# A change to a kernel

A Trainium2 kernel in raw Bass. Each change is traced through the code before it is run; then its result is given, and at the end why.

## The inputs

From the reference program:

~~~python
D_MODEL = 1024
BATCH = 1
SEQ = 1024
DEPTH = 2
GRID_W = 64
CTX_LEN = 256
BRANCH = 256
MIX_WIDTH = 4 * BRANCH
CONV_K = 3
ATT_HEADS = 4
ATT_KV_HEADS = 2
HEAD_DIM = 64
ROPE_THETA = 10000.0
Q_BLOCK = 128
HG_HEADS = 4
HG_DK = BRANCH // HG_HEADS
HG_DV = BRANCH // HG_HEADS
HG_CHUNK = 64
FN_GROUPS = 4
FN_DIM = BRANCH // FN_GROUPS
EPS = 1e-6
IN_SPLITS = (256, 256, 256, 256,
             256, 128, 128, 256,
             256, 256, 256, 256, 256,
             256, 256)
IN_COLS = 3584
DEPTH_2 = 1
N_ATTN_HEADS = 16
QK_NOPE_DIM = 64
QK_ROPE_DIM = 32
V_HEAD_DIM = 64
Q_LORA_RANK = 384
KV_LORA_RANK = 256
ATTN_SCALE = (QK_NOPE_DIM + QK_ROPE_DIM) ** -0.5
N_SSD_HEADS = 16
SSD_HEAD_DIM = 64
SSD_GROUPS = 2
HEADS_PER_GROUP = N_SSD_HEADS // SSD_GROUPS
SSD_STATE = 128
SSD_CONV = 5
SSD_CHUNK = 128
D_INNER = N_SSD_HEADS * SSD_HEAD_DIM
GN = SSD_GROUPS * SSD_STATE
XBC_WIDTH = D_INNER + 2 * GN
ATTN_WIDTH = N_ATTN_HEADS * V_HEAD_DIM
D_FF = 2816
FFN_CONV = 3
def setup_inputs(seed=0):
    out = dict(first_inputs(seed))
    for name, value in second_inputs(seed + 1).items():
        if name != "x":
            out[name + "_2"] = value
    return out
def setup_inputs(seed=0):
    import zlib
    import numpy as np
    out = dict(_drawn_inputs(seed))
    spreads = {}
    factors = {'ctx': 8.0,
     'c_ctx': 6.066,
     'q_norm_g': 8.0,
     'k_norm_g': 8.0,
     'hgrn_lb': 5.538,
     'hgrn_norm_g': 3.657,
     'ctx_2': 3.024,
     'q_norm_2': 8.0,
     'ssd_conv_b_2': 5.704,
     'ssd_d_2': 7.409,
     'ffn_conv_b_2': 8.0}
    for name, (base, spread) in spreads.items():
        noise = np.random.default_rng([zlib.crc32(name.encode()), seed]).standard_normal(out[name].shape)
        drawn = base * np.exp(spread * noise) if base else spread * noise
        out[name] = __import__('jax').numpy.asarray(drawn.astype(out[name].dtype))
    for name, factor in factors.items():
        out[name] = (out[name] * factor).astype(out[name].dtype)
    return out
~~~

## The kernel

This version passes the check below. Parts that the changes do not touch are left out, as marked.

~~~python
import numpy as np
import concourse.bass as bass
import concourse.mybir as mybir
from contextlib import ExitStack
from concourse.alu_op_type import AluOpType as ALU
ACT = mybir.ActivationFunctionType
AX = mybir.AxisListType
F32 = mybir.dt.float32
U32 = mybir.dt.uint32
F32R = mybir.dt.float32r
P = 128
D = 1024
KD = D // P
CTX, LAT = 256, 1024
T = CTX + LAT
NT, CT_, = T // P, CTX // P
# ... lines 17 to 19 left out
HALF = 512
# ... lines 21 to 24 left out
QL, KVL, RD, NOPE = 384, 256, 32, 64
# ... lines 26 to 38 left out
A_B = A_A + NT * D * 4
A_R = A_B + NT * D * 4
A_C = A_R + 77 * 1024
# ... lines 42 to 46 left out
    def at(self, name, shape, offset, dt=F32):
        self.n += 1
        return self.nc.alloc_sbuf_tensor_at(f"{name}_{self.n}", shape, dt, offset=self.base + offset)
    def sems(self, *names):
        self.n += 1
        return [self.nc.alloc_semaphore(f"{n}_{self.n}") for n in names]
# ... lines 53 to 67 left out
        self.k, self.chunks, self.limit, self.then = k, chunks, limit, then
        self.ring = [k.at(f"w{i}", [P, KD * HALF], A_W + i * W_BYTES) for i in range(W_SLOTS)]
# ... lines 70 to 76 left out
        first = self.taken
# ... lines 78 to 98 left out
        src = self.chunks[c][0]
# ... lines 100 to 170 left out
        self.first, self.n_moves = KD, n_moves
# ... lines 172 to 182 left out
    def place(self, j):
        return self.source(j) if j < 8 else self.bt[:, j - 8, :] if j < 10 else self.ct[:, j - 10, :]
# ... lines 185 to 191 left out
    def bank(self, m):
        return self.k.ps[:, 6 + m % 2, :]
# ... lines 194 to 283 left out
def project_split(k, jobs, *rooms, moves=(), beside=None, banks=8):
    nc, ws, ps = k.nc, k.ws, k.ps
    NX, NW = 2, 3
# ... lines 287 to 323 left out
    def place(name, shape):
        for room in rooms:
            if room.o + int(np.prod(shape[1:])) * 4 <= room.end:
                return room(name, shape, F32R)
        assert False, name
# ... lines 329 to 343 left out
    def landed(engine, n, upto=99):
# ... lines 345 to 444 left out
    nc, ws, ps, d = k.nc, k.ws, k.ps, k.d
    mods, nt = k.mods, len(tiles)
    lay, rows = Layout(k, A_R, A_C), Layout(k, A_B, A_R)
# ... lines 448 to 458 left out
    def bank(n, half):
        return 4 + 2 * (n % 2) + half
# ... lines 461 to 480 left out
            def out(n):
                t, s = tiles[n]["t"], tiles[n]["stream"]
                dve.wait_ge(transposed, 2 * n + 2)
                for q in range(4):
                    kk = 4 + q
                    ins = dve.tensor_scalar(xt[:, kk, t * P:(t + 1) * P], ps[:, bank(n, 1), q * P:(q + 1) * P],
                                            cols[:, 1, kk, s:s + 1], cols[:, 0, kk, s:s + 1], ALU.mult, ALU.add)
                ins.then_inc(evac_dve, 1)
# ... lines 489 to 512 left out
            def out(n):
                t, s = tiles[n]["t"], tiles[n]["stream"]
                act.wait_ge(transposed, 2 * n + 1)
                for kk in range(4):
                    ins = act.activation(xt[:, kk, t * P:(t + 1) * P], ps[:, bank(n, 0), kk * P:(kk + 1) * P], ACT.Identity,
                                         bias=cols[:, 0, kk, s:s + 1], scale=cols[:, 1, kk, s:s + 1])
                ins.then_inc(evac_act, 1)
# ... lines 520 to 560 left out
class Heads(Beside):
    NH, NQ, HALVES = 6, 4, ((0, 5), (5, 10))
    def __init__(self, k, layer, qkv, qt, kt, v, lay, first):
        self.k, self.layer, self.qkv, self.qt, self.kt, self.v, self.first = k, layer, qkv, qt, kt, v, first
        NH = self.NH
# ... lines 566 to 691 left out
def recurrence(k, qk, a, v, o, sums, outputs, lay, mods=None):
    nc, ps, d = k.nc, k.ps, k.d
# ... lines 694 to 697 left out
    first = want.index(True)
# ... lines 699 to 958 left out
    nc, ps, d = k.nc, k.ps, k.d
    gain = lay("gain", [P, 2])
    moved, gain_in, mean_done, rooted, inverted, scaled, transposed, evacuated = sems = k.sems(
        "moved", "gain_in", "mean_done", "rooted", "inverted", "scaled", "transposed", "evacuated")
# ... lines 963 to 1018 left out
    lay = Layout(k, A_R, A_C)
# ... lines 1020 to 1025 left out
    rows = [k.at(f"qkv{i}", [P, NT // 2, HALF], yt + 4 * i * T * 4) for i in range(2)]
# ... lines 1027 to 1030 left out
    project_split(k, [tm(HALF, lambda s, n: qkv(n), "copy", all_tiles),
                      fm(BR, lambda c: YT[:, 2 + c, :], "silu", ALL_BLOCKS),
                      dict(fm(HALF, lambda s: gate[:, s % 2, :], "copy", ALL_BLOCKS), second="times_silu",
                           free=lambda engine: heads.free(engine, 0)),
                      dict(fm(HALF, lambda s: u[:, s % 2, :], "copy", ALL_BLOCKS), second="times",
                           free=lambda engine: heads.free(engine, 1))], Layout(k, lay.o, A_C), beside=heads, banks=6)
# ... lines 1037 to 1042 left out
    lay = Layout(k, A_R, A_C)
# ... lines 1044 to 1048 left out
    lay = Layout(k, A_R + 2 * T * 4, A_C)
    fourier(k, fu, YT, ctx_out, lay, [(done_rows[:, 0:2, :], YT[:, 0:2, :])])
    lay = Layout(k, A_R, A_C)
# ... lines 1052 to 1061 left out
                      tm(BR, lambda s, n: v[:, n, :], "copy", all_tiles)],
                  Layout(k, A_B, A_B + 4 * T * 4), Layout(k, lay.o, A_C), beside=gates)
    lay = Layout(k, rest, A_C)
# ... lines 1065 to 1071 left out
    nc, ps, d = k.nc, k.ps, k.d
# ... lines 1073 to 1132 left out
            def out(t):
                dve.wait_ge(transposed, t + 1)
                for c in range(2):
                    dve.tensor_scalar(ckvT[:, c, t * P:(t + 1) * P], ps[:, 2 * (t % 2) + 1, c * P:(c + 1) * P],
                                      gkv[:, c:c + 1], None, ALU.mult)
                dve.tensor_copy(krT[0:RD, t * P:(t + 1) * P], ps[0:RD, 2 * (t % 2) + 1, 2 * P:3 * P]).then_inc(out_dve, 1)
# ... lines 1139 to 1178 left out
    nc, ps, d = k.nc, k.ps, k.d
# ... lines 1180 to 1184 left out
    ready, copied, swapped, turned, first_half, second_half = sems = k.sems(
        "products_ready", "plain_copied", "swapped", "turned", "first_half", "second_half")
# ... lines 1187 to 1235 left out
class PairProjections:
    def __init__(self, k, n, cqT, ckvT, krT, qr, Q, V, wts):
        self.k, self.n = k, n
        self.cqT, self.ckvT, self.krT, self.qr, self.Q, self.V, self.wts = cqT, ckvT, krT, qr, Q, V, wts
        self.sems = k.sems("pair_weights_in0", "pair_weights_in1", "pair_products", "queries_out", "values_out", "rope_placed")
# ... lines 1241 to 1243 left out
        self.kh, self.kl, self.k_high, self.k_low, self.q_high, self.q_low = kh, kl, k_high, k_low, q_high, q_low
        self.pv_done, self.pairs_scored, self.pairs_summed = pv_done, pairs_scored, pairs_summed
# ... lines 1246 to 1252 left out
    def wait_out(self, engine, p, g):
        if g < 3:
            engine.wait_ge(self.k_low, 3 * p + g + 1)
        elif g < 5:
            engine.wait_ge(self.q_out, 2 * p + g - 2)
        else:
            engine.wait_ge(self.v_out, 3 * p + g - 4)
    def products(self, pe, p, g, bank):
        ps, ckvT, cqT = self.k.ps, self.ckvT, self.cqT
# ... lines 1262 to 1280 left out
        ps, Q = self.k.ps, self.Q
# ... lines 1282 to 1302 left out
    def keys_low(self, dve, p, g, bank):
        ps, (t0, tn) = self.k.ps, ALL_BLOCKS[g]
        dve.wait_ge(self.k_high, 3 * p + g + 1)
        for odd in range(2):
            rows, cols = slice(64 * odd, 64 * odd + 64), slice(t0, t0 + tn)
# ... lines 1308 to 1310 left out
    def place_rope(self, pool, p):
        h, Q, qr = 2 * p, self.Q, self.qr
# ... lines 1313 to 1317 left out
class Decays(Beside):
    def __init__(self, k, dt, w_end, tot, eac, acT, lay):
        self.k, self.dt, self.w_end, self.tot, self.eac, self.acT, self.first = k, dt, w_end, tot, eac, acT, 1
# ... lines 1321 to 1323 left out
        self.ones = lay("ones", [P, P])
# ... lines 1325 to 1331 left out
        for dst, src in ((self.bias, d["ssd_dt_bias_2"]), (self.alog, d["ssd_a_log_2"])):
# ... lines 1333 to 1336 left out
    def totals(self):
# ... lines 1338 to 1397 left out
        ps = self.k.ps
# ... lines 1399 to 1418 left out
def ssd_scan(k, xs, bt, ct, btm, dt, acT, tri, w_end, tot, eac, y, skip, lay, lay2, room):
    nc, ps, d = k.nc, k.ps, k.d
    NLT = LAT // P
# ... lines 1422 to 1424 left out
    U = NT
    xw = [[room(f"xw{w}{i}", [P, D]) for i in range(2)] for w in range(2)]
    S = [[room(f"s{w}{i}", [P, D]) for i in range(2)] for w in range(2)]
# ... lines 1428 to 1435 left out
     placed, z_ready, exped, w_ready, diag_done, y_out) = sems = k.sems(
# ... lines 1437 to 1467 left out
    with nc.Block() as block:
# ... lines 1469 to 1600 left out
        def _(dve):
# ... lines 1602 to 1610 left out
            def add(t, g, what, done=off_added):
# ... lines 1612 to 1614 left out
                else:
                    first = min(t, NLT - 1 - t)
# ... lines 1617 to 1672 left out
        def _(act):
            def place(i, m):
                src = acT[:, i, :]
                if m == 0 and i >= 2:
                    act.wait_ge(z_ready, 8 * (i - 1))
                ins = act.activation(R[i % 2][:, m, :], src, ACT.Identity, bias=sel[:, 8 + m:9 + m], scale=sel[:, m:m + 1])
                if m < 4:
                    ins = act.activation(L[i % 2][:, m, :], src, ACT.Identity, bias=sel[:, 20 + m:21 + m],
                                         scale=sel[:, 16 + m:17 + m])
                if m == 7:
                    ins.then_inc(placed, 1)
# ... lines 1684 to 1698 left out
def ffn_up(k, XT, G, rooms):
    nc, ps, d, ws = k.nc, k.ps, k.d, k.ws
    NX, NW, NB = 3, 2, LAT // HALF
    NPASS = KF // 2
    def place(name, shape, dt=F32):
        for room in rooms:
            if room.o + (int(np.prod(shape[1:])) * 4 + 31) // 32 * 32 <= room.end:
                return room(name, shape, dt)
        assert False, name
# ... lines 1708 to 1714 left out
    PER = NB * (KD - 1) + 4 * NB
# ... lines 1716 to 1727 left out
    with nc.Block() as block:
# ... lines 1729 to 1772 left out
        def _(act):
# ... lines 1774 to 1783 left out
            for x in range(NPASS * KD * NB):
# ... lines 1785 to 1789 left out
                if b == 0:
# ... lines 1791 to 1793 left out
                    act.copy(wh[w % NW][:, :], ws.tile(chunks[jj])[:, kk, :]).then_inc(w_high, 1)
# ... lines 1795 to 1851 left out
def fourier(k, fu, yt, ctx_out, lay, moves):
    nc, ps, d, ws = k.nc, k.ps, k.d, k.ws
    M = LAT // 2
    NM = M // P
# ... lines 1856 to 1860 left out
    both = [[lay(f"sum{i}", [P, 257]), lay(f"difference{i}", [P, 257])] for i in range(2)]
# ... lines 1862 to 1865 left out
    items = ([("ctx", t) for t in range(CT_)] if ctx_out else []) + [("lat", j) for j in range(NM)]
# ... lines 1867 to 1984 left out
class Modulations:
# ... lines 1986 to 1989 left out
        self.one = k.at("one", [1, 2], A_C + P * 4 + 128)
        self.ready = {}
    def begin(self, first, last, bank, lay, col=0):
        k, ws = self.k, self.k.ws
        self.first, self.last, self.bank, self.col = first, last, bank, slice(col, col + P)
# ... lines 1995 to 2003 left out
    def bias_of(self, i):
# ... lines 2005 to 2007 left out
        src = (d["b_mod"][0:1, :], d["b_mod"][1:2, :], d["b_mod_2"][0:1, :])[which]
# ... lines 2009 to 2015 left out
        bank = self.bank(j)
# ... lines 2017 to 2040 left out
    def finish(self, act):
        n = self.last - self.first
        for j in range(2):
            act.wait_ge(self.stored[j], 16 * ((n - j + 1) // 2))
# ... lines 2045 to 2059 left out
        self.places = dict(tmp=[y[:, i, :] for i in range(3)], x=[y[:, 3 + i, :] for i in range(3)], trash=self.z[2][:, :])
# ... lines 2061 to 2065 left out
        self.sems = self.sems + self.z_in
# ... lines 2067 to 2161 left out
def project_normalize(k, y, kt, tiles, sizes, xt, mod_cols, gain, lay, gates, post=None, pre=None, stored=None, beside=None):
    nc, ps, d, ws = k.nc, k.ps, k.d, k.ws
    NX, NW, NS, NB = 3, 2, 3, 3
    PER = 4
# ... lines 2166 to 2169 left out
    groups, at = [], nf
# ... lines 2171 to 2177 left out
    for g, mine in enumerate(groups):
        chunks = list(ws.take(n_chunks))
        for kk in range(kt):
            last = kk == kt - 1
            ws.count += len(mine) if last else 1
            steps.append(dict(g=g, kk=kk, chunk=chunks[kk // PER], t0=tiles[mine[0]]["yt"] * P, tn=P * len(mine),
                              last=last, after=ws.count))
# ... lines 2185 to 2191 left out
    S = len(steps)
    xh, xl = ([lay(f"x_{p}{i}", [P, most], F32R) for i in range(NX)] for p in ("high", "low"))
    wh, wl = ([lay(f"w_{p}{i}", [P, D], F32R) for i in range(NW)] for p in ("high", "low"))
    places = beside.places if beside else {}
# ... lines 2196 to 2207 left out
    sems = k.sems("rows_in", "cols_in", "squared", "rooted", "dve_chain", "scaled", "transposed", "evac_act", "evac_dve",
                  "gate_ready", "x_high", "x_low", "w_high", "w_low", "drained_act", "drained_dve", "gated", "squares_spent")
# ... lines 2210 to 2212 left out
    sems = sems + x_in
    if stored is None:
        stored = k.sems(*[f"sum_stored{i}" for i in range(NS)])
        sems = sems + stored
# ... lines 2217 to 2251 left out
    before = [list(range(nf))] + groups
    with nc.Block() as block:
# ... lines 2254 to 2324 left out
                    step_ready[n, "sum"] = link(dve.tensor_tensor(x[:, :], tmp[(n - nf) % NB][:, :], x[:, :], ALU.add))
# ... lines 2326 to 2397 left out
        def _(act):
# ... lines 2399 to 2482 left out
            for i, s in enumerate(steps):
# ... lines 2484 to 2491 left out
                act.copy(wh[i % NW][:, :], ws.tile(s["chunk"])[:, s["kk"] % PER, :]).then_inc(w_high, 1)
# ... lines 2493 to 2557 left out
                sp.dma_start(xs[n % NS][:, :], tiles[n]["src"]).then_inc(x_in[n % NS], 16)
# ... lines 2559 to 2583 left out
        self.k, self.LB, self.a, self.key, self.first = k, layer > 0, a, key, first
        self.e = [lay(f"e{i}", [P, T]) for i in range(2)]
        self.ones = lay("ones", [P, 1])
# ... lines 2587 to 2693 left out
class Scan:
    def __init__(self, k, direction, qk, a, outputs, lay):
# ... lines 2696 to 2705 left out
        self.S = [lay(f"s{n}{i}", [P, 2, HD]) for i in range(2)]
# ... lines 2707 to 2709 left out
        self.bank, self.keys_bank = 2 * direction, 4 + direction
        (self.masks_in, self.zeroed, self.subbed, self.x_exped, self.x_scaled, self.exped, self.ke_scaled, self.qe_scaled,
         self.products, self.masked, self.ke_t, self.ket_out, self.s_ready, self.state_out, self.o_ready, self.o_out
         ) = self.sems = k.sems(*[s + n for s in (
             "masks_in", "zeroed", "subtracted", "x_exped", "x_scaled", "exped", "ke_scaled", "qe_scaled",
             "level_products", "masked", "ke_turned", "ket_out", "state_products", "state_out", "o_ready", "o_out")])
    def tile(self, tensor, u):
        t = self.order[u]
        return tensor[:, :, t * P:(t + 1) * P]
    def of_tile(self, tensor, u):
        return tensor[:, self.order[u], :, :]
    def factors(self, u, h):
        first = self.qk[:, self.direction, self.order[u], :, :]
        return bass.AP(first.tensor, first.offset, [first.ap[0], [2 * h, P // h], [NT * 2 * P + h, 2], [1, h]])
    def halves(self, view, h):
        r = view.rearrange("p c (n s h) -> p c n s h", s=2, h=h)
        return [r[:, :, :, i, :] for i in range(2)]
def latent_attention(k, out, lay, scale, pairs):
    nc, ps = k.nc, k.ps
    NPT, NSB, PART = 6, 3, 2 * P
    kh = [[lay(f"k_high{i}{s}", [P, T], F32R) for s in range(2)] for i in range(2)]
    kl = [[lay(f"k_low{i}{s}", [P, T], F32R) for s in range(2)] for i in range(2)]
    qh = [[lay(f"q_high{i}{s}", [P, HALF], F32R) for s in range(2)] for i in range(2)]
    ql = [[lay(f"q_low{i}{s}", [P, HALF], F32R) for s in range(2)] for i in range(2)]
    mx = [lay(f"mx{i}", [P, 2 * HALF // P], F32R) for i in range(2)]
    ones = lay("ones", [P, HD])
# ... lines 2736 to 2792 stand in the diff
    with nc.Block() as block:
        @block.sync
        def _(sp):
            for u in range(U):
                if u % 2 == 0 and u // 2 + 1 < pairs.n and u:
                    pairs.load(sp, u // 2 + 1, u // 2 + 2)
                for s in range(2):
                    sp.wait_ge(maxed, 2 * NQ * u + NQ * (s + 1))
                    sp.wait_ge(q_low, 2 * u + s + 1)
                    for j in range(NQ):
                        sp.dma_start(qh[u % 2][s][ROW[s]:ROW[s] + 1, j * P:(j + 1) * P].bitcast(F32),
                                     mx[u % 2][:, NQ * s + j:NQ * s + j + 1].bitcast(F32)).then_inc(row_set[u % 2][s], 16)
                if u == 0:
                    k.ws.load_until(sp, k.ws.taken)
        @block.gpsimd
        def _(pool):
            def constant_rows(i, s):
                a, b = (64, 96) if s == 0 else (0, 64)
# ... lines 2811 to 2823 stand in the diff
                    for s in range(2):
                        a, m = acc[u % 2][s][:, :], tile_no(u, i, s)
                        pool.wait_ge(exped, m + 1)
                        if i > 1:
# ... lines 2828 to 2862 stand in the diff
                    pe.wait_ge(row_set[u % 2][s], row_sets(u))
                wait_ring(pe, u, i, s)
                o, keys = ps[:, bank(u, i, s), :], slice(i * P, (i + 1) * P)
                (a, b), (a1, b1) = ROWS[s], ROWS_MAX[s]
                high, low = kh[u // 2 % 2][s], kl[u // 2 % 2][s]
                pe.matmul(o, high[a1:b1, keys], qh[u % 2][s][a1:b1, :], start=True, stop=False)
                pe.matmul(o, high[a:b, keys], ql[u % 2][s][a:b, :], start=False, stop=False)
                pe.matmul(o, low[a:b, keys], qh[u % 2][s][a:b, :], start=False, stop=True).then_inc(st_ready, 1)
            def group(p, g):
                wait_ring(pe, "group", p, g)
                pairs.products(pe, p, g, bank("group", p, g))
            def pv(u, i):
                pe.wait_ge(exped, tile_no(u, i, 1) + 1)
                if i == 0:
                    pe.wait_ge(pairs.v_out, 3 * (u // 2) + 3)
                    if u >= 2:
                        pe.wait_ge(normed, u - 1)
                for c in range(0, HALF, PART):
                    for s in range(2):
                        mm = pe.matmul(ps[s * HD:(s + 1) * HD, 6 + u % 2, c:c + PART], pairs.V[u // 2 % 2][:, i, s * HD:(s + 1) * HD],
                                       pt[tile_no(u, i, s) % NPT][:, c:c + PART], start=(i == 0 and c == 0),
# ... lines 2884 to 2890 stand in the diff
                        mm = pe.matmul(ps[s * HD:(s + 1) * HD, bank("sum", u), c:c + PART], ones[:, :],
                                       acc[u % 2][s][:, c:c + PART], start=(c == 0), stop=True, skip_group_check=True)
                mm.then_inc(summed, 1)
            for g in range(4):
                group(0, g)
            for r in range(2 * NQ):
                row_scores(0, r)
# ... lines 2898 to 2909 stand in the diff
                    if i == 2 and u:
                        sums(u - 1)
            for b in (len(STEPS) - 2, len(STEPS) - 1):
                pv(*STEPS[b])
            sums(U - 1)
        @block.scalar
        def _(act):
            def queries_high(u, s):
                a, b = ROWS[s]
                if u >= 2:
                    act.wait_ge(st_ready, tile_no(u - 2, KEYS - 1, 1) + 1)
                    act.wait_ge(q_low, 2 * (u - 2) + s + 1)
# ... lines 2922 to 2930 stand in the diff
                pairs.evacuate(act, 0, g, bank("group", 0, g))
            for u in range(U):
                for i in range(KEYS):
                    for s in range(2):
                        m = tile_no(u, i, s)
                        act.wait_ge(st_ready, m + 1)
                        if m >= NPT:
                            uu, ii = STEPS[(m - NPT) // 2]
                            act.wait_ge(pv_done, KEYS * uu + ii + 1)
# ... lines 2940 to 3017 stand in the diff
    NPT, NSB, PART = 6, 3, 2 * P
    k_all = [lay(f"k_low_high{i}", [P, T], F32R) for i in range(2)]
    k_one = [lay(f"k_high_one{i}", [P, T], F32R) for i in range(2)]
    q_two = [[lay(f"q_high_twice{i}{s}", [P, HALF], F32R) for s in range(2)] for i in range(2)]
    q_row = [[lay(f"q_low_row{i}{s}", [P, HALF], F32R) for s in range(2)] for i in range(2)]
    mx = [lay(f"mx{i}", [P, 2 * HALF // P], F32R) for i in range(2)]
    ones = lay("ones", [P, HD])
    rooms = Rooms(lay2, lay)
    pt = [kt.rearrange("p g t -> p (g t)")[:, i * HALF:(i + 1) * HALF] for i in range(5)]
    pt += [rooms(f"pt{i}", [P, HALF])[:, :] for i in range(NPT - len(pt))]
    acc = [[rooms(f"acc{i}{s}", [P, HALF]) for s in range(2)] for i in range(2)]
    rec = [rooms(f"rec{i}", [P, HALF]) for i in range(2)]
    (k_high, k_low, k_both, q_high, q_low, set_, s_ready, maxed, st_ready, exped, pv_done, added, late_done,
     totals, summed, copied, inverted, gated, normed) = sems = k.sems(
        "k_high", "k_low", "k_both", "q_high", "q_low", "ones_set", "row_scores", "row_maxed",
        "scores", "probs", "pv", "probs_added", "late_added", "probs_totals", "probs_summed", "sums_copied", "sums_inverted", "gated", "normed")
    row_set = [k.sems(*[f"max_row_set{i}{s}" for s in range(2)]) for i in range(2)]
    U = len(units)
    steps_of = [w["nk"] // P for w in units]
# ... lines 3037 to 3042 left out
    STEPS = [(u, i) for u in range(U) for i in range(steps_of[u])]
    LONG = T // P
    def tile_no(u, i, s):
        return 2 * (s0[u] + i) + s
# ... lines 3047 to 3053 left out
    def rows_at(u, i):
        if u + 1 >= U:
            return [], []
        rows = r0[u + 2] - r0[u + 1]
        if steps_of[u] < LONG:
            return [], [2 * i, 2 * i + 1]
        before, after = {1: 0, 3: 2, 5: 4, 7: 6, 8: 7}, {2: 1, 4: 3, 6: 5}
        return [r for j, r in before.items() if j == i and r < rows], [r for j, r in after.items() if j == i and r < rows]
    def row_bank(u, r):
        return 5 if u == 0 and r % 2 else 0
# ... lines 3064 to 3070 left out
    ring, jobs = {}, []
# ... lines 3072 to 3082 left out
    def bank(*job):
        return 3 + ring[job] % NSB
    def wait_ring(pe, *job):
        n = ring[job] - NSB
        if n >= 0:
            kind, count = jobs[n]
            pe.wait_ge(exped if kind == "tile" else copied, count)
    with nc.Block() as block:
        @block.sync
        def _(sp):
            for u, w in enumerate(units):
                for s in range(2):
                    per = w["nq"] // P
                    sp.wait_ge(maxed, r0[u] + (s + 1) * per)
                    if u >= 2:
                        sp.wait_ge(st_ready, last_tile(u - 2) + 1)
# ... lines 3099 to 3104 left out
        def _(pool):
            def keys_low(g):
                pool.wait_ge(k_high, g + 1)
                pool.tensor_tensor(k_all[g][0:HD, :], kt[0:HD, g, :], k_one[g][0:HD, :].bitcast(F32), ALU.subtract
                                   ).then_inc(k_low, 1)
            def queries_low(u, s):
                w = units[u]
                pool.wait_ge(q_high, 2 * u + s + 1)
                if u >= 2:
                    pool.wait_ge(st_ready, last_tile(u - 2) + 1)
                pool.tensor_tensor(q_row[u % 2][s][0:HD, 0:w["nq"]], w["q"][s], q_two[u % 2][s][0:HD, 0:w["nq"]].bitcast(F32),
                                   ALU.subtract).then_inc(q_low, 1)
# ... lines 3117 to 3121 left out
            for u in range(U):
                if u >= 2:
                    pool.wait_ge(summed, u - 1)
                for i in range(1, early(u)):
                    for s in range(2):
                        a, m = acc[u % 2][s][:, 0:units[u]["nq"]], tile_no(u, i, s)
                        pool.wait_ge(exped, m + 1)
                        first = a if i > 1 else pt[tile_no(u, 0, s) % NPT][:, 0:units[u]["nq"]]
# ... lines 3130 to 3139 left out
        def _(pe):
            def row_scores(u, r):
                w, (s, c) = units[u], row_place(u, r)
                g, at = r0[u] + r, row_bank(u, r)
                pe.wait_ge(q_high, 2 * u + s + 1)
                if u == 0:
                    pe.wait_ge(k_high, 1)
                    if r >= 2:
                        pe.wait_ge(maxed, r - 1)
                else:
                    if r == 0:
                        pe.wait_ge(k_both, w["kid"] + 1)
                        pe.wait_ge(k_low, w["kid"] + 1)
                    pe.wait_ge(maxed, g)
                for b in range(0, w["nk"], HALF):
                    n = min(HALF, w["nk"] - b)
                    if u == 0:
                        mm = pe.matmul(ps[:, at + b // HALF, 0:n], q_two[0][s][0:HD, c:c + P], k_one[0][0:HD, b:b + n],
                                       start=True, stop=True)
                    else:
                        mm = pe.matmul(ps[:, at + b // HALF, 0:n], q_two[u % 2][s][:, c:c + P], k_all[w["kid"]][:, b:b + n],
                                       start=True, stop=True)
                mm.then_inc(s_ready, 1)
            def scores(u, i, s):
# ... lines 3164 to 3175 left out
            def pv(u, i):
                w = units[u]
                pe.wait_ge(exped, tile_no(u, i, 1) + 1)
                if i == 0 and u >= 2:
                    pe.wait_ge(normed, u - 1)
# ... lines 3181 to 3185 left out
                mm.then_inc(pv_done, 1)
            def sums(u):
# ... lines 3188 to 3190 left out
                if steps_of[u] == LONG:
                    pe.wait_ge(totals, 2 * u + 2)
                else:
                    pe.wait_ge(added, a0[u + 1])
                wait_ring(pe, "sum", u)
# ... lines 3196 to 3199 left out
                mm.then_inc(summed, 1)
# ... lines 3201 to 3221 left out
        def _(act):
            def keys(g):
                act.copy(k_one[g][0:HD + 1, :], kt[0:HD + 1, g, :]).then_inc(k_high, 1)
            def keys_again(g):
                act.copy(k_all[g][HD:P, :], kt[0:HD, g, :]).then_inc(k_both, 1)
            def queries(u, s):
                w = units[u]
                if u >= 2:
                    act.wait_ge(st_ready, last_tile(u - 2) + 1)
                    act.wait_ge(q_low, 2 * (u - 2) + s + 1)
                act.copy(q_two[u % 2][s][0:HD, 0:w["nq"]], w["q"][s])
                act.copy(q_two[u % 2][s][HD:P, 0:w["nq"]], w["q"][s]).then_inc(q_high, 1)
            def sums_out(u):
                w = units[u]
                act.wait_ge(summed, u + 1)
                if u >= 2:
                    act.wait_ge(normed, u - 1)
                act.copy(rec[u % 2][:, 0:w["nq"]], ps[:, bank("sum", u), 0:w["nq"]]).then_inc(copied, 1)
# ... lines 3240 to 3246 left out
            act.wait_ge(k_low, 2)
            summed_out = 0
            for g, (u, i) in enumerate(STEPS):
# ... lines 3250 to 3252 left out
                for s in range(2):
                    m = tile_no(u, i, s)
                    act.wait_ge(st_ready, m + 1)
                    if m >= NPT:
                        uu, ii = STEPS[(m - NPT) // 2]
                        act.wait_ge(pv_done, s0[uu] + ii + 1)
                        if ii < early(uu):
                            act.wait_ge(added, a0[uu] + 2 * (max(ii, 1) - 1) + s + 1)
                        else:
                            act.wait_ge(totals, 2 * uu + s + 1)
                    act.activation(pt[m % NPT][:, 0:w["nq"]], ps[:, bank(u, i, s), 0:w["nq"]], ACT.Exp, scale=scale
                                   ).then_inc(exped, 1)
                if g % 2 == 0 and g >= 2 and STEPS[g - 2][1] == 0 and STEPS[g - 2][0] >= 1:
                    sums_out(STEPS[g - 2][0] - 1)
                    summed_out += 1
            for u in range(summed_out, U):
                sums_out(u)
        @block.vector
        def _(dve):
            def maxima(u, r):
                w, g = units[u], r0[u] + r
                dve.wait_ge(s_ready, g + 1)
                if r == 0 and u >= 2:
                    for done in row_set[u % 2]:
                        dve.wait_ge(done, row_sets[u - 2])
                nb = (w["nk"] + HALF - 1) // HALF
                src = ps[:, row_bank(u, r):row_bank(u, r) + nb, :].rearrange("p a b -> p (a b)")[:, 0:w["nk"]]
                dve.tensor_reduce(mx[u % 2][:, r:r + 1], src, AX.X, ALU.max, negate=True).then_inc(maxed, 1)
            def add_late(u):
                nq = units[u]["nq"]
# ... lines 3283 to 3293 stand in the diff
                dve.wait_ge(copied, u + 1)
                part = rec[u % 2][:, c:c + P]
                dve.reciprocal(part, part).then_inc(inverted, 1)
            def finish(u):
                w = units[u]
                r = rec[u % 2][:, 0:w["nq"]]
                dve.wait_ge(inverted, p0[u + 1])
                dve.tensor_tensor(r, r, w["out"], ALU.mult).then_inc(gated, 1)
                dve.wait_ge(gated, u + 1)
                dve.wait_ge(pv_done, s0[u + 1])
                dve.tensor_tensor(w["out"], ps[:, 6 + u % 2, 0:w["nq"]], r, ALU.mult).then_inc(normed, 1)
                dve.wait_ge(normed, u + 1)
            dve.memset(ones[:, :], 1.0).then_inc(set_, 1)
            for r in range(r0[1]):
                maxima(0, r)
            for g, (u, i) in enumerate(STEPS):
                if i == 0 and u >= 1 and steps_of[u - 1] == LONG:
                    add_late(u - 1)
                before, after = rows_at(u, i)
                for m in before + after:
                    maxima(u + 1, m)
# ... lines 3315 to 3329 left out
        self.k, self.layer, self.u, self.gate, self.first = k, layer, u, gate, 0
# ... lines 3331 to 3358 left out
def first(k):
# ... lines 3360 to 3366 left out
def build_program(nc, d, out):
    k = K(nc, d, out)
    k.base = (nc.sbuf_base + 31) // 32 * 32
    with ExitStack() as ctx:
        k.ps = ctx.enter_context(nc.psum_tensor("ps", [P, 8, HALF], F32))
# ... lines 3372 to 3379 left out
        def rows(name, t):
# ... lines 3381 to 3384 left out
        def tile(t, src, res=False, store=None, yt=None):
# ... lines 3386 to 3399 left out
def second_block(k, XA, rows, tile):
# ... lines 3401 to 3405 left out
    lay = Layout(k, A_R, A_C)
# ... lines 3407 to 3409 left out
    cqT, ckvT, krT = lay("cq_t", [P, 3, LAT]), lay("ckv_t", [P, 2, T]), lay("kr_t", [P, T])
    after = lay.o
# ... lines 3412 to 3419 left out
    lay = Layout(k, after, A_C)
    Q = [lay(f"q{i}", [P, LAT]) for i in range(2)]
    room = Layout(k, A_W, A_A)
    V = [lay(f"v{i}", [P, NT, P]) for i in range(2)]
    lw = tail()
    wts = [[lw(f"wq{i}", [P, 3, P]), lw(f"wk{i}", [P, 2, P]), lw(f"wv{i}", [P, 2, P])] for i in range(2)]
    pairs = PairProjections(k, NH2 // 2, cqT, ckvT, krT, qr, Q, V, wts)
# ... lines 3427 to 3438 left out
    lay = Layout(k, A_R, A_C)
# ... lines 3440 to 3445 left out
    def job(n):
# ... lines 3447 to 3466 left out
    lay = Layout(k, A_R, A_C)
# ... lines 3468 to 3478 left out
def constants():
# ... lines 3480 to 3484 left out
        same = s // (2 * h) == t // (2 * h)
# ... lines 3486 to 3501 left out
    place = np.arange(P) % 32
    own = (place[:, None] % 8 == np.arange(8)[None, :]).astype(np.float32)
    block = (r[:, None] // 32 == np.arange(4)[None, :]).astype(np.float32)
    late = (place >= 16).astype(np.float32)[:, None]
# ... lines 3506 to 3545 left out
~~~

## The check

Each version is built for the chip and then run in the instruction-level simulator with its race detector on. The run must end, and the outputs must be finite and agree with the reference within bounds. A version can fail by a data race, a semaphore race, a deadlock, NaN or inf, wrong values, a read of memory that it has not written, or a refusal by the build. The simulator fills memory that was never written with NaN and refuses most reads of bytes that still belong to an earlier tile.

## Change 1, to the kernel above

~~~diff
--- before.py
+++ after.py
@@ -2736,57 +2736,58 @@
     pt = [pairs.krT[:, i * HALF:(i + 1) * HALF] for i in range(2)]
     pt += [lay(f"pt{i}", [P, HALF])[:, :] for i in range(NPT - len(pt))]
     acc = [[lay(f"acc{i}{s}", [P, HALF]) for s in range(2)] for i in range(2)]
-    late = [lay(f"late{s}", [P, HALF]) for s in range(2)]
-    rec = late[0]
-    (k_high, k_low, q_high, q_low, rows_set, zeroed, rows_copied, s_ready, maxed, st_ready, exped, pv_done, added, late_done,
-     summed, inverted, normed) = sems = k.sems(
-        "k_high", "k_low", "q_high", "q_low", "rows_set", "zeroed", "rows_copied", "row_scores", "row_maxed", "scores", "probs", "pv",
-        "probs_added", "late_added", "probs_summed", "sums_inverted", "normed")
+    rec = [lay(f"rec{i}", [P, HALF]) for i in range(2)]
+    zero = lay("zero", [P, 1])
+    (k_high, k_low, q_high, q_low, ones_set, rope_set, zeroed, consts_set, rows_copied, s_ready, maxed, st_ready, exped, pv_done,
+     added, late_done, totals, summed, copied, inverted, normed) = sems = k.sems(
+        "k_high", "k_low", "q_high", "q_low", "ones_set", "rope_set", "zeroed", "consts_set", "rows_copied", "row_scores", "row_maxed",
+        "scores", "probs", "pv", "probs_added", "late_added", "probs_totals", "probs_summed", "sums_copied", "sums_inverted", "normed")
     row_set = [k.sems(*[f"max_row_set{i}{s}" for s in range(2)]) for i in range(2)]
     U, KEYS, NQ = 2 * pairs.n, T // P, HALF // P
     ROWS, ROWS_MAX, ROW = [(0, 96), (0, P)], [(0, 97), (0, P)], [96, 32]
     EARLY = KEYS - 2
-    ADDS = 2 * EARLY
+    ADDS = 2 * (EARLY - 1)
     STEPS = [(u, i) for u in range(U) for i in range(KEYS)]
-    ENDS = [0, 1, 2, 4, 5, 6, 8, 8, 8, 8]
+    BEFORE, AFTER = {1: 0, 3: 2, 5: 4, 7: 6, 8: 7}, {2: 1, 4: 3, 6: 5}
     def tile_no(u, i, s):
         return 2 * (KEYS * u + i) + s
-    def rows_at(u, i):
-        return list(range(ENDS[i - 1] if i else 0, ENDS[i])) if u + 1 < U else []
+    def rows_at(u, i, places):
+        return [r for j, r in places.items() if j == i and u + 1 < U]
+    def row_bank(u, r):
+        return 5 if u == 0 and r % 2 else 0
     def groups_at(u, i):
         p = u // 2 + 1
         at = {1: 0, 2: 1, 3: 2, 5: 3, 7: 4} if u % 2 == 0 else {3: 5, 5: 6, 7: 7}
         return [(p, at[i])] if p < pairs.n and i in at else []
     def row_sets(u):
         return 16 * NQ * (u // 2 + 1)
-    ring, jobs = {}, []
+    places, before_it, last = {}, {}, {}
+    def place(job, at):
+        places[job], before_it[job] = at, last.get(at)
+        last[at] = job
     for g in range(8):
-        ring["group", 0, g] = len(jobs)
-        jobs.append(("group", 0, g))
-    for n, (u, i) in enumerate(STEPS):
-        for s in range(2):
-            ring[u, i, s] = len(jobs)
-            jobs.append((u, i, s))
-        for p, g in groups_at(u, i):
-            ring["group", p, g] = len(jobs)
-            jobs.append(("group", p, g))
+        place(("group", 0, g), 3 + g % 2)
+    turn = 0
+    for u, i in STEPS:
+        ring = [(u, i, 0), (u, i, 1)] + [("group", *group) for group in groups_at(u, i)]
         if i == 2 and u:
-            ring["sum", u - 1] = len(jobs)
-            jobs.append(("sum", u - 1))
-    ring["sum", U - 1] = len(jobs)
-    jobs.append(("sum", U - 1))
+            ring.append(("sum", u - 1))
+        for job in ring:
+            place(job, 3 + turn % NSB)
+            turn += 1
+    place(("sum", U - 1), 3 + turn % NSB)
     def bank(*job):
-        return 3 + ring[job] % NSB
+        return places[job]
     def wait_ring(pe, *job):
-        n = ring[job] - NSB
-        if n < 0:
+        first = before_it[job]
+        if first is None:
             return
-        if jobs[n][0] == "group":
-            pairs.wait_out(pe, *jobs[n][1:])
-        elif jobs[n][0] == "sum":
-            pe.wait_ge(inverted, jobs[n][1] + 1)
+        if first[0] == "group":
+            pairs.wait_out(pe, *first[1:])
+        elif first[0] == "sum":
+            pe.wait_ge(copied, first[1] + 1)
         else:
-            pe.wait_ge(exped, tile_no(*jobs[n]) + 1)
+            pe.wait_ge(exped, tile_no(*first) + 1)
     pairs.uses(kh, kl, k_high, k_low, q_high, q_low, pv_done,
                lambda engine, p: engine.wait_ge(st_ready, tile_no(2 * p + 1, KEYS - 1, 1) + 1),
                lambda engine, p: engine.wait_ge(pv_done, KEYS * (2 * p + 2)))
@@ -2811,13 +2812,38 @@
                 for j, parts in enumerate((kh, kl)):
                     pool.tensor_copy(parts[i][s][a:b, :], parts[0][s][a:b, :]).then_inc(rows_copied, 1)
                     pool.wait_ge(rows_copied, 2 * s + j + 1)
+            def queries_low(u, s):
+                a, b = ROWS[s]
+                pool.wait_ge(q_high, 2 * u + s + 1)
+                if u >= 2:
+                    pool.wait_ge(st_ready, tile_no(u - 2, KEYS - 1, 1) + 1)
+                pool.tensor_tensor(ql[u % 2][s][a:b, :], pairs.Q[s][a:b, u % 2 * HALF:(u % 2 + 1) * HALF],
+                                   qh[u % 2][s][a:b, :].bitcast(F32), ALU.subtract).then_inc(q_low, 1)
+            pool.memset(pairs.Q[1][32:64, :], 0.0).then_inc(zeroed, 1)
+            pool.wait_ge(zeroed, 1)
             pairs.place_rope(pool, 0)
             pool.wait_ge(pairs.placed, 1)
-            pool.wait_ge(rows_set, 2)
-            for s in range(2):
-                constant_rows(1, s)
+            pool.wait_ge(ones_set, 2)
+            pool.tensor_copy(kh[0][1][32:64, :], zero[32:64, 0:1].to_broadcast([32, T])).then_inc(consts_set, 1)
+            pool.wait_ge(consts_set, 1)
+            pool.tensor_copy(kh[0][1][32:33, :], ones[32:33, 0:1].to_broadcast([1, T])).then_inc(consts_set, 1)
+            pool.wait_ge(consts_set, 2)
+            pool.tensor_copy(kh[0][0][96:97, :], ones[96:97, 0:1].to_broadcast([1, T])).then_inc(consts_set, 1)
+            pool.wait_ge(consts_set, 3)
+            queries_low(0, 0)
+            pool.wait_ge(q_low, 1)
+            queries_low(0, 1)
+            pool.wait_ge(q_low, 2)
+            pool.tensor_copy(kl[0][1][32:64, :], zero[32:64, 0:1].to_broadcast([32, T])).then_inc(consts_set, 1)
+            pool.wait_ge(consts_set, 4)
+            pool.tensor_copy(kh[1][0][96:97, :], ones[96:97, 0:1].to_broadcast([1, T])).then_inc(consts_set, 1)
+            pool.wait_ge(consts_set, 5)
+            pool.wait_ge(rope_set, 4)
             n = 0
             for u in range(U):
+                if u == 1:
+                    for s in range(2):
+                        constant_rows(1, s)
                 if u >= 2:
                     pool.wait_ge(summed, u - 1)
                 for i in range(1, EARLY):
@@ -2828,35 +2854,40 @@
                             pool.wait_ge(added, n - 1)
                         pool.tensor_tensor(a, a if i > 1 else pt[tile_no(u, 0, s) % NPT], pt[m % NPT], ALU.add).then_inc(added, 1)
                         n += 1
+                    if u + 1 < U and i in (2, 4):
+                        queries_low(u + 1, i // 2 - 1)
                     if i == 4 and u % 2 == 0 and u // 2 + 1 < pairs.n:
                         pool.wait_ge(added, n)
                         pairs.place_rope(pool, u // 2 + 1)
                         pool.wait_ge(pairs.placed, u // 2 + 2)
-                for s in range(2):
-                    pool.wait_ge(late_done, 2 * u + s + 1)
-                    pool.wait_ge(added, n - 1)
-                    pool.tensor_tensor(acc[u % 2][s][:, :], acc[u % 2][s][:, :], late[s][:, :], ALU.add).then_inc(added, 1)
-                    n += 1
         @block.tensor
         def _(pe):
             def row_scores(u, r):
                 s, g = r // NQ, 2 * NQ * u + r
                 a, b = ROWS[s]
+                if u == 0 and r % NQ == 0:
+                    pe.wait_ge(rope_set, s + 1)
+                    if s == 1:
+                        pe.wait_ge(consts_set, 2)
                 if r == 0:
-                    pe.wait_ge(rows_set, 2)
                     if u == 2:
                         pe.wait_ge(rows_copied, 4)
                     pe.wait_ge(k_high, 3 * (u // 2) + 3)
                 pe.wait_ge(q_high, 2 * u + s + 1)
-                if g >= 1:
+                if u >= 1:
                     pe.wait_ge(maxed, g)
-                c = r % NQ * P
+                elif r >= 2:
+                    pe.wait_ge(maxed, r - 1)
+                c, at = r % NQ * P, row_bank(u, r)
                 for t in range(0, T, HALF):
                     n = min(HALF, T - t)
-                    mm = pe.matmul(ps[:, t // HALF, 0:n], qh[u % 2][s][a:b, c:c + P], kh[u // 2 % 2][s][a:b, t:t + n],
+                    mm = pe.matmul(ps[:, at + t // HALF, 0:n], qh[u % 2][s][a:b, c:c + P], kh[u // 2 % 2][s][a:b, t:t + n],
                                    start=True, stop=True)
                 mm.then_inc(s_ready, 1)
             def scores(u, i, s):
+                if u == 0 and i == 0:
+                    pe.wait_ge(rope_set, 4)
+                    pe.wait_ge(consts_set, 5)
                 if i == 0:
                     pe.wait_ge(k_low, 3 * (u // 2) + 3)
                     pe.wait_ge(q_low, 2 * u + s + 1)
@@ -2884,7 +2915,7 @@
                                        stop=(i == KEYS - 1), skip_group_check=True)
                 mm.then_inc(pv_done, 1)
             def sums(u):
-                pe.wait_ge(added, ADDS * (u + 1))
+                pe.wait_ge(totals, 2 * u + 2)
                 wait_ring(pe, "sum", u)
                 for c in range(0, HALF, PART):
                     for s in range(2):
@@ -2898,12 +2929,14 @@
                 if r < 4:
                     group(0, 4 + r)
             for n, (u, i) in enumerate(STEPS):
+                for r in rows_at(u, i, BEFORE):
+                    row_scores(u + 1, r)
                 for s in range(2):
                     scores(u, i, s)
+                for r in rows_at(u, i, AFTER):
+                    row_scores(u + 1, r)
                 for p, g in groups_at(u, i):
                     group(p, g)
-                for r in rows_at(u, i):
-                    row_scores(u + 1, r)
                 if n % 2 == 0 and n >= 2:
                     for b in (n - 2, n - 1):
                         pv(*STEPS[b])
@@ -2922,9 +2955,14 @@
                 act.wait_ge(pairs.placed, u // 2 + 1)
                 act.wait_ge(pairs.q_out, u + 1)
                 act.copy(qh[u % 2][s][a:b, :], pairs.Q[s][a:b, u % 2 * HALF:(u % 2 + 1) * HALF]).then_inc(q_high, 1)
+            def sums_out(u):
+                act.wait_ge(summed, u + 1)
+                if u >= 2:
+                    act.wait_ge(normed, u - 1)
+                act.copy(rec[u % 2][:, :], ps[:, bank("sum", u), :]).then_inc(copied, 1)
             for g in range(4):
                 pairs.evacuate(act, 0, g, bank("group", 0, g))
-            act.wait_ge(rows_set, 2)
+            act.wait_ge(zeroed, 1)
             queries_high(0, 0)
             queries_high(0, 1)
             for g in range(4, 8):
@@ -2940,78 +2978,75 @@
                             if ii < EARLY:
                                 act.wait_ge(added, ADDS * uu + 2 * (max(ii, 1) - 1) + s + 1)
                             else:
-                                act.wait_ge(late_done, 2 * uu + s + 1)
+                                act.wait_ge(totals, 2 * uu + s + 1)
+                        if m < 2:
+                            act.wait_ge(rope_set, 4)
                         act.activation(pt[m % NPT], ps[:, bank(u, i, s), :], ACT.Exp, scale=scale).then_inc(exped, 1)
                     if u + 1 < U and i < 2:
                         queries_high(u + 1, i)
                     for p, g in groups_at(u, i):
                         pairs.evacuate(act, p, g, bank("group", p, g))
+                    if i == 2 and u:
+                        sums_out(u - 1)
+            sums_out(U - 1)
         @block.vector
         def _(dve):
-            def constant_rows():
-                krT, zero = pairs.krT, late[1]
-                dve.memset(ones[:, :], 1.0)
-                dve.memset(zero[32:64, 0:1], 0.0)
-                dve.tensor_copy(kh[0][1][0:32, :], krT[0:RD, :])
-                dve.tensor_copy(kh[0][0][64:96, :], krT[0:RD, :]).then_inc(rows_set, 1)
-                dve.wait_ge(rows_set, 1)
-                dve.tensor_tensor(kl[0][1][0:32, :], krT[0:RD, :], kh[0][1][0:32, :].bitcast(F32), ALU.subtract)
-                for part in (kh, kl):
-                    dve.tensor_copy(part[0][1][32:64, :], zero[32:64, 0:1].to_broadcast([32, T]))
-                for i in range(2):
-                    dve.tensor_copy(kh[i][0][96:97, :], ones[96:97, 0:1].to_broadcast([1, T]))
-                dve.memset(pairs.Q[1][32:64, :], 0.0).then_inc(zeroed, 1)
-                dve.wait_ge(zeroed, 1)
-                dve.tensor_copy(kl[0][0][64:96, :], kl[0][1][0:32, :])
-                dve.tensor_copy(kh[0][1][32:33, :], ones[32:33, 0:1].to_broadcast([1, T])).then_inc(rows_set, 1)
-                dve.wait_ge(rows_set, 2)
             def maxima(u, r):
                 dve.wait_ge(s_ready, 2 * NQ * u + r + 1)
                 if r == 0 and u >= 2:
                     for done in row_set[u % 2]:
                         dve.wait_ge(done, row_sets(u - 2))
-                src = ps[:, 0:3, :].rearrange("p a b -> p (a b)")[:, 0:T]
+                src = ps[:, row_bank(u, r):row_bank(u, r) + 3, :].rearrange("p a b -> p (a b)")[:, 0:T]
                 dve.tensor_reduce(mx[u % 2][:, r:r + 1], src, AX.X, ALU.max, negate=True).then_inc(maxed, 1)
-            def queries_low(u, s):
-                a, b = ROWS[s]
-                dve.wait_ge(q_high, 2 * u + s + 1)
-                dve.tensor_tensor(ql[u % 2][s][a:b, :], pairs.Q[s][a:b, u % 2 * HALF:(u % 2 + 1) * HALF],
-                                  qh[u % 2][s][a:b, :].bitcast(F32), ALU.subtract).then_inc(q_low, 1)
             def add_late(u):
-                for s in range(2):
-                    a, b = (tile_no(u, EARLY + j, s) for j in range(2))
-                    dve.wait_ge(exped, b + 1)
-                    if u >= 1:
-                        dve.wait_ge(added, ADDS * u)
-                    dve.tensor_tensor(late[s][:, :], pt[a % NPT], pt[b % NPT], ALU.add).then_inc(late_done, 1)
-            def normalise(u):
-                dve.wait_ge(summed, u + 1)
+                for j in range(2):
+                    for s in range(2):
+                        m, a = tile_no(u, EARLY + j, s), acc[u % 2][s][:, :]
+                        dve.wait_ge(exped, m + 1)
+                        if j == 0:
+                            dve.wait_ge(added, ADDS * (u + 1))
+                        else:
+                            dve.wait_ge(late_done, 2 * u + s + 1)
+                        dve.tensor_tensor(a, a, pt[m % NPT], ALU.add).then_inc(late_done if j == 0 else totals, 1)
+            def invert(u, c):
+                dve.wait_ge(copied, u + 1)
+                part = rec[u % 2][:, c * P:(c + 1) * P]
+                dve.reciprocal(part, part).then_inc(inverted, 1)
+            def finish(u):
+                dve.wait_ge(inverted, NQ * (u + 1))
                 dve.wait_ge(pv_done, KEYS * (u + 1))
-                dve.reciprocal(rec[:, :], ps[:, bank("sum", u), :]).then_inc(inverted, 1)
-                dve.wait_ge(inverted, u + 1)
-                dve.tensor_tensor(out(u), ps[:, 6 + u % 2, :], rec[:, :], ALU.mult).then_inc(normed, 1)
+                dve.tensor_tensor(out(u), ps[:, 6 + u % 2, :], rec[u % 2][:, :], ALU.mult).then_inc(normed, 1)
                 dve.wait_ge(normed, u + 1)
-            constant_rows()
+            krT = pairs.krT
+            dve.memset(zero[:, :], 0.0).then_inc(ones_set, 1)
+            dve.memset(ones[:, :], 1.0).then_inc(ones_set, 1)
+            dve.tensor_copy(kh[0][0][64:96, :], krT[0:RD, :]).then_inc(rope_set, 1)
+            dve.tensor_copy(kh[0][1][0:32, :], krT[0:RD, :]).then_inc(rope_set, 1)
             for g in range(3):
                 pairs.keys_low(dve, 0, g, bank("group", 0, g))
             for r in range(2 * NQ):
                 maxima(0, r)
-                if r < 2:
-                    queries_low(0, r)
+                if r == 3:
+                    dve.wait_ge(rope_set, 2)
+                    for low, rows in ((kl[0][0], slice(64, 96)), (kl[0][1], slice(0, 32))):
+                        dve.tensor_tensor(low[rows, :], krT[0:RD, :], kh[0][1][0:32, :].bitcast(F32), ALU.subtract
+                                          ).then_inc(rope_set, 1)
             for u, i in STEPS:
                 if i == 0 and u:
                     add_late(u - 1)
-                if i == 3 and u:
-                    normalise(u - 1)
+                for r in rows_at(u, i, BEFORE) + rows_at(u, i, AFTER):
+                    maxima(u + 1, r)
                 for p, g in groups_at(u, i):
                     if g < 3:
                         pairs.keys_low(dve, p, g, bank("group", p, g))
-                for r in rows_at(u, i):
-                    maxima(u + 1, r)
-                if u + 1 < U and i in (1, 2):
-                    queries_low(u + 1, i - 1)
+                if u and 4 <= i < 4 + NQ:
+                    invert(u - 1, i - 4)
+                if u and i == KEYS - 1:
+                    finish(u - 1)
             add_late(U - 1)
-            normalise(U - 1)
+            for c in range(NQ):
+                invert(U - 1, c)
+            finish(U - 1)
     k.done(sems + row_set[0] + row_set[1] + pairs.sems)
 def branch_attention(k, units, kt, v, lay, lay2, scale):
     nc, ps = k.nc, k.ps
@@ -3283,11 +3318,10 @@
                 for j in range(2):
                     for s in range(2):
                         m, a = tile_no(u, LONG - 2 + j, s), acc[u % 2][s][:, 0:nq]
+                        dve.wait_ge(exped, m + 1)
                         if j == 0:
-                            dve.wait_ge(exped, m + 1)
                             dve.wait_ge(added, a0[u + 1])
                         else:
-                            dve.wait_ge(exped, m + 1)
                             dve.wait_ge(late_done, 2 * u + s + 1)
                         dve.tensor_tensor(a, a, pt[m % NPT][:, 0:nq], ALU.add).then_inc(late_done if j == 0 else totals, 1)
             def invert(u, c):
~~~

### Trace

1. Hunks in order.
- H1: `late` goes; `rec[2]` and `zero` [P,1] come; new semaphores; `ADDS` = 2·7 = 14; `BEFORE`/`AFTER`; `row_bank` 5 for odd rows of u=0; prologue groups on banks 3,4; ring restarts at bank 3; sum banks freed by `copied`.
- H2: Pool gains `queries_low`, the Q[1] memset, constant rows; `constant_rows(1,s)` moves to u==1.
- H3: Pool's final adds go; row_scores waits and banks change; scores gains waits at (0,0).
- H4: sums waits `totals`.
- H5: PE order of row_scores.
- H6: `sums_out`; ACT waits `zeroed`.
- H7: exp waits; DVE prologue, add_late, invert, finish.
- H8: branch_attention hoists one identical wait.

2. Constants: KEYS=10, NQ=4, EARLY=8. U=2·pairs.n, 16 for 16 heads. Pool adds i=1..7, two each: 14 per unit, equal to `ADDS`. BEFORE gives rows 0,2,4,6,7 and AFTER rows 1,3,5, at steps 1..8 in order 0..7, so `maxed` counts g in order.

3. Banks in u=0. Even rows use 0..2, odd rows 5..7 (T=1280: 512, 512, 256). Groups use 3,4. Row r waits `maxed>=r-1`, so row r-2 on the same banks is reduced. group(0,4) on bank 3 waits wait_out of group 2 (`k_low>=3`), group 5 waits group 3, and so on. Can scores(0,0,·) on banks 3,4 hit groups 6,7? `before_it` names them: `v_out>=2`, `v_out>=3`. Can scores(0,1,0) on bank 5, with `before_it` None, hit maxima(0,7) reading 5..7? row_scores(1,0) precedes it on PE and waits `maxed>=8`; also scores(0,0,1) waits row_set[0][1], whose DMAs follow `maxed>=8`. pv on bank 6 comes later still.

4. Rope rows. DVE writes kh[0][0][64:96] (rope_set 1), kh[0][1][0:32] (2), and after maxima(0,3) both kl rows (3,4), behind `dve.wait_ge(rope_set, 2)`. Row 0 waits 1; row 4 waits 2 and `consts_set>=2`; scores(0,0) waits 4 and `consts_set>=5`. The subtract's two SBUF inputs both start at partition 0. krT is also pt[0], pt[1]: exps m<2 wait `rope_set>=4`, after the last krT read. maxima(0,3) needs only `rope_set>=1`, so no cycle arises.

5. Pool constants. `ones_set>=2` covers both memsets. Each copy is followed by a wait on its own count. Starts are partitions 32 and 96. kh[1][0][96] is written at count 5; constant_rows(1,0) covers 64:96 only. `zeroed` precedes ACT's queries_high(0,1) and Pool's own reads. constant_rows(1,s) at u==1 reads set-0 rows, ordered by `rope_set>=4` and `consts_set`. row_scores(2,0), at step (1,1), waits `rows_copied>=4`; Pool reaches u==1 after its u=0 adds, which need exped of tile (0,7,1). One wait in that loop is place_rope(1), whose body is left out.

6. queries_low on Pool. q_low order is (0,0),(0,1),(1,0),(1,1): counts 2u+s+1. It writes ql[u%2] after `st_ready` of the last tile of u-2. It reads qh rows a:b; for s=1 that includes row 32, which SP overwrites after `q_low>=2u+s+1`. For s=0 row 96 is outside 0:96. queries_low(u+1,1) follows the i=4 adds; SP's row DMA needs it only for scores(u+1,0). ACT's rewrite of qh waits `q_low>=2(u-2)+s+1`. The Q rewrites by evacuate and place_rope are in left-out lines; `pairs.uses` hands them q_low unchanged. Groups 3,4 of the next pair sit at (u,5),(u,7), u even, and Pool's read of half 1 needs only exped (u,4,1), so that wait is satisfiable.

7. Pool neighbours. queries_low at i=2 sits between adds and touches ql, qh, Q, none of which the adds write. At i=4 it is followed by place_rope(pool, p+1) with only `pool.wait_ge(added, n)` between. Does place_rope write Q rope rows that queries_low(u+1,1) is still reading? Q[s] is [P,LAT], one per head parity, shared by all pairs. queries_low(u+1,1) reads Q[1][0:128, 512:1024]. place_rope binds `Q, qr`; its writes and waits are left out. If it waits on q_low through `uses`, as it had to against DVE's read before, the order holds. The printed lines cannot settle this.

8. acc. add_late(u) j=0 waits `added>=14(u+1)`; j=1 waits `late_done>=2u+s+1`; late_done counts two per unit, totals likewise. sums(u) waits `totals>=2u+2`. Pool's rewrite for u+2 waits `summed>=u+1`.

9. pt reuse. exp m overwrites pt of m-6. For ii<8: `added>=14uu+2(max(ii,1)-1)+s+1`; ii=7,s=1 gives 14uu+14, the last add. For ii=8,9: `totals>=2uu+s+1`, covering both j. Tile (u,8,s) is replaced by m+6 = (u+1,1,s); tile (u,9,s) by (u+1,2,s). add_late(u) runs at DVE step (u+1,0), needing exped (u,9,1) and Pool's adds. DVE's prior step (u,9) holds finish(u-1), needing pv of unit u-1, long done. maxima(u+1,7) at (u,8) precedes. No cycle.

10. Sum bank and rec. PE's pv timing: n=10u+i; pv(u,8),(u,9) issue at step (u+1,0). sums(u-1) at step (u,2) comes after groups, matching the ring order tiles, group, sum. sums_out(u-1) follows evacuate at ACT's i==2, waits `summed>=u` and `normed>=u-2`. The next job on that bank waits `copied`. invert waits `copied>=u+1`; four per unit; finish waits `inverted>=4(u+1)` and `pv_done`. finish(u-1) runs at DVE step (u,9). pv(u+1,0) waits `normed>=u`, issued at PE step (u+1,2). finish(u-1) needs nothing beyond unit u. sums_out(u) overwriting rec[u%2] waits `normed>=u-1`, that is finish(u-2).

11. PE/DVE order with groups. At i=2, even u: PE runs scores, row 1, group 1; DVE runs maxima row 1, then keys_low g=1. At i=1: PE row 0, scores, group 0. row_scores(u+1,0) at (u,1) needs `q_high>=2u+3`: queries_high(u+1,0) after exps (u,0), waiting the last score of u-1 and `q_out>=u+2`. For u odd that is the new pair's group 3, count 2p+1, from step (u-1,5); for u=0, q_out 2 from prologue group 4. `k_high>=3p+3` came in unit u-1. Row 4 at (u,5) needs queries_high(u+1,1), issued at i=1. keys_low at (u,3) g=2 frees its bank for a tile of (u,4) or later; DVE reaches it after maxima row 2, which PE issued at (u,3).

12. Last trip. u=15 has no rows or groups. PE: pv(15,8),(15,9), sums(15); DVE add_late(15) gives totals 32; ACT sums_out(15) waits `normed>=14`; finish(14) ran at (15,9).

13. Space: `late` 2×2 KiB becomes `rec` 2×2 KiB, plus `zero`; growth is a few bytes. H8 issues the same waits.

14. No fault follows from the printed lines. The riskiest new access is odd rows on banks 5..7 in u=0, closed by `pe.wait_ge(maxed, g)` and the row_set wait, with the krT/pt alias closed by `act.wait_ge(rope_set, 4)`. The open place is step 7, Pool's Q read beside place_rope, decided by left-out lines; a fault there would be a data race. The forecast is a pass.

Verdict before the run: it passes the check (chance of passing: 66 in 100).

### Result

The version failed with a data race.

~~~text
RaceCondition: Serialization hazard (Pool instruction with Q7 core 4 reading SBUF partitions 64-79 then Pool instruction with Q7 core 0 reading SBUF partitions 64-79): the earlier instruction is Pool instruction #724 and engine Pool is only synchronized with Pool instructions through #722 when the current instruction issues; two Q7 cores both reading, or both writing, the same 16 SBUF partitions at the same time can corrupt data and hang the Pool engine (seen on trn2 hardware). Make the Pool engine wait for the earlier instruction's completion before it issues the current one.
Earlier instruction:
I-24661 :  PL TensorTensor wait:S[probs_added_425]>=12 out=[dt.float32@acc01_419_24362_set:[[512, 128], [1, 512]]] in=[dt.float32@acc01_419_24362_set:[[512, 128], [1, 512]], dt.float32@pt1_415_24358_set:[[512, 128], [1, 512]]] op=AluOpType.add  update:S[probs_added_425]++1
Current instruction:
I-24662 :  PL TensorCopy out=[dt.float32r@k_high10_397_24340_set+81920:[[1280, 32], [1, 1280]]] in=[dt.float32r@k_high00_395_24338_set+81920:[[1280, 32], [1, 1280]]]  update:S[rows_copied_425]++1
~~~

## Trying a fix

The message names the last Pool add of unit 0 (`added` >= 12, so `n` was 13), then the first copy of `constant_rows(1, 0)`. Cores count from the operand's start: the add starts at partition 0, so core 4 reads 64-79; the copy starts at 64, so core 0 reads them too. Moving `constant_rows` from the prologue to `if u == 1:` made them neighbours, and nothing waits for the fourteenth `added`. A wait on `n` before the copies supplies it, leaving the late placement intact. The same slip stands at `i == 4`: `queries_low(u + 1, 1)` now precedes `place_rope`, but `pool.wait_ge(added, n)` covers only the adds. `place_rope` likely uses other start partitions and writes `Q`; waiting for `q_low` at 2u + 4 closes that too.

~~~diff
--- before.py
+++ after.py
@@ -2843,4 +2843,5 @@
             for u in range(U):
                 if u == 1:
+                    pool.wait_ge(added, n)
                     for s in range(2):
                         constant_rows(1, s)
@@ -2859,4 +2860,5 @@
                     if i == 4 and u % 2 == 0 and u // 2 + 1 < pairs.n:
                         pool.wait_ge(added, n)
+                        pool.wait_ge(q_low, 2 * u + 4)
                         pairs.place_rope(pool, u // 2 + 1)
                         pool.wait_ge(pairs.placed, u // 2 + 2)
~~~

At u == 1, `n` is 14, so every unit 0 add has completed before the partition 64 copy issues. The count 2u + 4 is exactly what `queries_low(u + 1, 1)` brings `q_low` to. Both waits name earlier Pool instructions, whose own waits do not depend on what follows, so neither can deadlock. The remaining risk is a second fault that the early stop hid, in left-out lines or in the reordered exchanges between ACT, DVE and PE. Chance of passing: 82 in 100.

The patched version passed the check.

The run confirms the wait on `added` as a cure for the reported pair; the patched version was not run on a chip. The `q_low` wait guesses at the left-out body of `place_rope`, was not tested alone and may be more order than needed. That the same slip stands at `i == 4` is not borne out: in the failing run Pool had already gone through `queries_low(1, 1)` and `place_rope(pool, 1)` in unit 0, and the message names only the later pair. Given up is overlap between the last unit 0 adds and the first constant row copy and, unless the left-out lines of `place_rope` already wait on `q_low`, between `queries_low(u + 1, 1)` and `place_rope`. The late placement of `constant_rows` stays.

## Why change 1 failed

The deciding rule comes from the message: two Q7 cores may not read the same 16 SBUF partitions at once, even in different tensors. Before the change the constant row copies preceded every add, behind `pool.wait_ge(pairs.placed, 1)`.

The Trainium skill, "GPSIMD Engine Reference", says consecutive Pool instructions are no barrier between cores. Whether the two cores meet on trn2 depends on timing.

The trace in hindsight. Step 5 visited the move and closed it: "constant_rows(1,s) at u==1 reads set-0 rows, ordered by `rope_set>=4` and `consts_set`" and "Pool reaches u==1 after its u=0 adds". It checked the producers of the copied bytes. It took issue after the adds as enough and never asked what completion wait stands between the last add and the first copy.

Step 7, on Pool neighbours, skipped `constant_rows` and compared tensors only ("none of which the adds write"). That test cannot see a hazard defined on partitions. Step 14's "No fault follows from the printed lines" is false for the same reason. Its one open place, step 7, is not where the run failed; the patched version orders that read of `Q` before `place_rope` by the wait on `q_low`.

The printed code offered a pattern to compare with. In the prologue the Pool copies at partition offsets are each followed by a wait on their own count, and `place_rope` in the loop has `pool.wait_ge(added, n)` before it and a wait on `pairs.placed` after it. The `if u == 1:` block had no such wait in front.

To carry over. Disjoint tensors do not close the question, because the checker compares 16-partition groups, reads included.
